# A change to a kernel

A Trainium2 kernel in Tile. Each change is traced through the code before it is run; then its result is given, and at the end why.

## The inputs

From the reference program:

~~~python
D_MODEL = 1024
BATCH = 1
SEQ = 512
DEPTH = 2
HEAD_DIM = 64
A_HEADS = 4
DILATED_PATTERNS = ((128, 1), (512, 4), (2048, 16))
WIN_BLOCK = 64
B_HEADS = 8
MLA_Q_LORA = 384
MLA_KV_LORA = 256
MLA_NOPE = 64
MLA_ROPE = 32
MLA_V = 64
ROPE_THETA = 10000.0
C_HEADS = 4
DIFF_QK = 32
DIFF_V = 64
D_FF = 2816
QUERY_BLOCK = 128
EPS = 1e-6
NEG_INF = -1e30
A_COLS = 3 * A_HEADS * HEAD_DIM
B_COLS = MLA_Q_LORA + MLA_KV_LORA + MLA_ROPE
C_COLS = 2 * (C_HEADS * 2 * DIFF_QK) + C_HEADS * DIFF_V
N_IN = A_COLS + B_COLS + C_COLS
D_MIX = A_HEADS * HEAD_DIM + B_HEADS * MLA_V + C_HEADS * DIFF_V
kernel_name = "hybrid_dilated_mla_diff_macaron_encoder"
_drawn_inputs = setup_inputs
def setup_inputs(seed: int = 0) -> dict:
    key = jax.random.key(seed)
    ks = iter(jax.random.split(key, 32))
    f32 = jnp.float32
    def dense(shape, fan_in):
        return jax.random.normal(next(ks), shape, f32) * (fan_in ** -0.5)
    def gain(shape):
        return 1.0 + 0.02 * jax.random.normal(next(ks), shape, f32)
    return {
        "x": jax.random.normal(next(ks), (BATCH, SEQ, D_MODEL), f32),
        "positions": jnp.broadcast_to(jnp.arange(SEQ, dtype=jnp.int32), (BATCH, SEQ)),
        "ffn1_norm": gain((DEPTH, D_MODEL)),
        "ffn1_w_gate": dense((DEPTH, D_MODEL, D_FF), D_MODEL),
        "ffn1_w_up": dense((DEPTH, D_MODEL, D_FF), D_MODEL),
        "ffn1_w_down": dense((DEPTH, D_FF, D_MODEL), D_FF),
        "mix_norm": gain((DEPTH, D_MODEL)),
        "w_in": dense((DEPTH, D_MODEL, N_IN), D_MODEL),
        "mla_q_norm": gain((DEPTH, MLA_Q_LORA)),
        "mla_w_uq": dense((DEPTH, MLA_Q_LORA, B_HEADS * (MLA_NOPE + MLA_ROPE)), MLA_Q_LORA),
        "mla_kv_norm": gain((DEPTH, MLA_KV_LORA)),
        "mla_w_ukv": dense((DEPTH, MLA_KV_LORA, B_HEADS * (MLA_NOPE + MLA_V)), MLA_KV_LORA),
        "diff_lambda_q1": 0.1 * jax.random.normal(next(ks), (DEPTH, DIFF_QK), f32),
        "diff_lambda_k1": 0.1 * jax.random.normal(next(ks), (DEPTH, DIFF_QK), f32),
        "diff_lambda_q2": 0.1 * jax.random.normal(next(ks), (DEPTH, DIFF_QK), f32),
        "diff_lambda_k2": 0.1 * jax.random.normal(next(ks), (DEPTH, DIFF_QK), f32),
        "diff_head_norm": gain((DEPTH, DIFF_V)),
        "w_out": dense((DEPTH, D_MIX, D_MODEL), D_MIX),
        "ffn2_norm": gain((DEPTH, D_MODEL)),
        "ffn2_w_gate": dense((DEPTH, D_MODEL, D_FF), D_MODEL),
        "ffn2_w_up": dense((DEPTH, D_MODEL, D_FF), D_MODEL),
        "ffn2_w_down": dense((DEPTH, D_FF, D_MODEL), D_FF),
        "final_norm": gain((D_MODEL,)),
    }
def setup_inputs(seed=0):
    import zlib
    import numpy as np
    out = dict(_drawn_inputs(seed))
    spreads = {}
    factors = {'ffn1_norm': 4.17,
     'mix_norm': 2.944,
     'mla_q_norm': 8.0,
     'mla_kv_norm': 8.0,
     'diff_lambda_k2': 4.032,
     'diff_head_norm': 5.375,
     'ffn2_norm': 5.408,
     'final_norm': 2.741}
    for name, (base, spread) in spreads.items():
        noise = np.random.default_rng([zlib.crc32(name.encode()), seed]).standard_normal(out[name].shape)
        drawn = base * np.exp(spread * noise) if base else spread * noise
        out[name] = __import__('jax').numpy.asarray(drawn.astype(out[name].dtype))
    for name, factor in factors.items():
        out[name] = (out[name] * factor).astype(out[name].dtype)
    return out
~~~

## The kernel

This version passes the check below. Parts that the changes do not touch are left out, as marked.

~~~python
import heapq
import math
from contextlib import ExitStack
from functools import partial
import numpy as np
import concourse.bass as bass
import concourse.tile as tile
from concourse import mybir
F32 = mybir.dt.float32
F32R = mybir.dt.float32r
I32 = mybir.dt.int32
AF = mybir.ActivationFunctionType
ALU = mybir.AluOpType
AX = mybir.AxisListType
P = 128
D = 1024
S = 512
DEPTH = 2
DFF = 2816
# ... lines 20 to 26 stand in the diff
CUT = 288
A_SLOPE = [2.0 ** -(2 * i + 1) for i in range(4)]
C_SLOPE = [2.0 ** -(2 * i + 2) for i in range(4)]
BIG = 3.0e38
G_F1, G_MIX, G_F2, G_FIN, G_Q, G_KV, G_DH = 0, 16, 32, 48, 56, 62, 66
NG = 68
C_ID, C_BONES, C_ONES, C_INV, C_SGN, C_CSC, C_ASC = 0, 128, 256, 384, 385, 386, 388
NCONST = 390
class Base:
    def __init__(self, pool, shape, dtype, name, n):
        self.pool, self.shape, self.dtype, self.name, self.n = pool, list(shape), dtype, name, n
        self.log = []
        self.users = 0
        self.tile = self.place = None
class View:
    def __init__(self, base, box, shape, cuts, plain=True):
        self.base, self.box, self.shape, self.cuts, self.plain = base, box, shape, cuts, plain
    def __getitem__(self, idx):
        if not isinstance(idx, tuple):
            idx = (idx,)
        box, shape = list(self.box), []
        dim = 0
        for d, n in enumerate(self.shape):
            i = idx[d] if d < len(idx) else slice(None)
            if isinstance(i, int):
                lo, hi = i, i + 1
            else:
                lo, hi, _ = i.indices(n)
                shape.append(len(range(*i.indices(n))))
            if self.plain:
                a = self.dims[d] if hasattr(self, "dims") else d
                box[a] = (box[a][0] + lo, box[a][0] + hi)
        v = View(self.base, box, shape, self.cuts + [lambda t: t[idx]], self.plain)
        if self.plain:
            dims = self.dims if hasattr(self, "dims") else list(range(len(self.shape)))
            v.dims = [a for d, a in enumerate(dims) if not (d < len(idx) and isinstance(idx[d], int))]
            if any(isinstance(i, slice) and i.step not in (None, 1) for i in idx):
                v.plain = False
        return v
    def _same(self, cut, shape=None, plain=None):
        v = View(self.base, self.box, self.shape if shape is None else shape, self.cuts + [cut],
                 self.plain if plain is None else plain)
# ... lines 69 to 71 left out
    def bitcast(self, dt):
        return self._same(lambda t: t.bitcast(dt))
    def rearrange(self, pattern, shape, **kw):
        return self._same(lambda t: t.rearrange(pattern, **kw), shape, False)
    def broadcast_to(self, shape):
        return self._same(lambda t: t.broadcast_to(shape), shape, False)
    def real(self):
        t = self.base.tile
        for c in self.cuts:
            t = c(t)
        return t
    def free(self):
        n = 1
# ... lines 85 to 90 stand in the diff
def overlap(a, b):
    return all(x[0] < y[1] and y[0] < x[1] for x, y in zip(a, b))
class Engine:
    def __init__(self, rec, name, nc_eng):
        self.rec, self.name, self.nc_eng = rec, name, nc_eng
    def __getattr__(self, what):
        fn = getattr(self.nc_eng, what)
        def record(*args, after=(), **kw):
            return self.rec.add(self.name, what, fn, args, kw, after)
        return record
SETS = {AF.Silu: 1, AF.Exp: 2, AF.Ln: 2, AF.Sin: 3}
HOP = {("PE", "ACT"): 140, ("PE", "DVE"): 140, ("ACT", "DVE"): 70, ("DVE", "ACT"): 70, ("ACT", "PE"): 205, ("DVE", "PE"): 200,
       ("POOL", "PE"): 90, ("ACT", "POOL"): 155, ("DVE", "POOL"): 145, ("POOL", "ACT"): 15, ("POOL", "DVE"): 15}
class Recorder:
    def __init__(self, nc, pools, sizes, window):
        self.nc = nc
        self.pools, self.sizes, self.window = pools, sizes, window
        self.ops = []
        self.n = 0
        self.hold = {}
        self.tensor = Engine(self, "PE", nc.tensor)
        self.vector = Engine(self, "DVE", nc.vector)
        self.scalar = Engine(self, "ACT", nc.scalar)
        self.gpsimd = Engine(self, "POOL", nc.gpsimd)
        self.sync = Engine(self, "DMA", nc.sync)
    def tile(self, pool, shape, dtype, name):
        self.n += 1
        b = Base(pool, shape, dtype, f"{name}_{self.n}", self.n)
        return View(b, [(0, s) for s in shape], list(shape), [])
    def cost(self, eng, what, args, kw, out):
        n = out.free() if isinstance(out, View) else 1
        psum = any(isinstance(a, View) and a.base.pool == "psum" for a in args[1:])
# ... lines 123 to 126 left out
        if eng == "DVE":
            if what in ("tensor_copy", "tensor_scalar") and not psum:
# ... lines 129 to 131 left out
            return 65 + 1.05 * n + (64 if any(isinstance(a, View) and a.free() == 1 for a in args[1:]) else 0), 60
        if eng == "ACT":
            if what == "preload_act_table_set":
                return 1283, 0
            t = (55 if psum else 95) + 0.835 * n
# ... lines 137 to 145 stand in the diff
        o.prio, o.hold = o.idx, self.hold
        views = [a for a in list(args) + list(kw.values()) if isinstance(a, View)]
        out = args[0] if args and isinstance(args[0], View) else None
        o.writes = [v for v in (out, kw.get("accum_out")) if v is not None]
        if eng == "DMA" and out is None:
            out = next(iter(views))
        o.reads = [v for v in views if not any(v is w for w in o.writes)] + list(after)
        o.dur, o.lat = self.cost(eng, what, args, kw, out)
        o.func = 2 if what == "preload_act_table_set" else SETS.get(args[2], 0) if what == "activation" else 0
        deps = set()
        for v in o.reads:
            for i, box, w in v.base.log:
                if w and overlap(box, v.box):
                    deps.add(i)
        for v in o.writes:
            for i, box, w in v.base.log:
                if overlap(box, v.box):
                    deps.add(i)
# ... lines 164 to 166 left out
        for v in o.reads:
            v.base.log.append((o.idx, v.box, False))
        for v in o.writes:
            inside = lambda box: all(y[0] <= x[0] and x[1] <= y[1] for x, y in zip(box, v.box))
            v.base.log = [e for e in v.base.log if not inside(e[1])] if v.plain else v.base.log
            v.base.log.append((o.idx, v.box, True))
        o.deps = deps
        self.ops.append(o)
        return o
    def spans(self):
        first, last = {}, {}
# ... lines 178 to 181 left out
        load = {p: np.zeros(len(self.ops) + 1, np.int32) for p in self.sizes}
# ... lines 183 to 187 left out
    def schedule(self):
# ... lines 189 to 192 left out
        for o in ops:
            waits[o.idx] = len(o.deps)
            for i in o.deps:
                outs[i].append(o.idx)
        load, first, last = self.spans()
# ... lines 198 to 200 left out
        left = {}
# ... lines 202 to 205 left out
        done = [False] * len(ops)
        oldest = 0
        table = 0
        order = []
        for o in ops:
            if not waits[o.idx]:
# ... lines 212 to 214 left out
        while nleft:
            while releases and releases[0][0] <= t:
                _, k, pool, n = heapq.heappop(releases)
# ... lines 218 to 299 left out
        return order
    def issue(self):
        for o in self.schedule():
            for b in o.bases.values():
                if b.tile is None:
                    kw = {} if b.place is None else {"tag": f"{b.pool}{b.place}"}
                    b.tile = self.pools[b.pool].tile(b.shape, b.dtype, name=b.name, **kw)
            real = lambda a: a.real() if isinstance(a, View) else a
            o.fn(*[real(a) for a in o.args], **{k: real(a) for k, a in o.kw.items()})
def slowly(steps, n):
    for _ in steps:
        for _ in range(n):
            yield
def finish(steps):
    while True:
# ... lines 315 to 318 left out
class Kern:
    def __init__(self, ctx, tc, io, out):
        self.nc = tc
        self.io = io
        self.out = out
        self.n = 0
        self.nd, self.ba = [], [[] for _ in range(4)]
        self.running = []
    def name(self, s):
        self.n += 1
        return f"{s}_{self.n}"
    def slot(self, s, dt=F32, parts=P):
# ... lines 331 to 341 stand in the diff
        return self.nc.tile("psum", [P, S], F32, s)
    def col(self, s, n=1):
        return self.nc.tile("small", [P, n], F32, s)
    def start(self, steps):
        self.running.append(steps)
    def tick(self):
        for g in list(self.running):
            if next(g, 1):
                self.running.remove(g)
    def ticking(self, steps):
        for _ in steps:
            self.tick()
    def settle(self):
        while self.running:
# ... lines 356 to 367 stand in the diff
    def load_piece(self, n):
# ... lines 369 to 380 stand in the diff
            nc.gpsimd.dma_start(t[:, 1], b[0], accum_op=ALU.add)
        elif kind == "b":
            nc.sync.dma_start(t[:, 1], b[3])
        else:
            nc.sync.dma_start(t[:, 0], b[2])
            nc.gpsimd.dma_start(t[:, 0], b[3], accum_op=ALU.add)
            nc.sync.dma_start(t[:, 1], b[1])
        return t
    def split_piece(self, n):
        nc = self.nc
# ... lines 391 to 419 stand in the diff
        mm = partial(self.nc.tensor.matmul, **kw)
        mm(ps, a[0], b[0], start=first, stop=False)
        mm(ps, a[0], b[1], start=False, stop=False)
        mm(ps, a[1], b[0], start=False, stop=last)
    class Norm:
        pass
    def norm_chunk(self, nm, src, gain, last):
        nc = self.nc
        lo = None
        if gain is not None and nm.fold:
            self.start(self.norm_fold(nm, src, gain, nm.n))
            nm.n += 1
        elif gain is not None:
            lo = self.norm_split(nm, src, gain)
        sq = self.slot("sq")
        nc.scalar.activation(sq, src, AF.Square)
# ... lines 436 to 438 left out
        if nm.acc is None:
            nm.acc = sq
        else:
            nc.gpsimd.tensor_tensor(nm.acc, nm.acc, sq, ALU.add)
# ... lines 443 to 447 left out
    def norm_split(self, nm, src, gain):
        nc = self.nc
        hi, lo = self.pair("xg")
        nc.scalar.activation(hi, src, AF.Copy, scale=gain)
        nm.xg.append((hi, lo))
        return lambda: nc.vector.scalar_tensor_tensor(lo, src, gain, hi.bitcast(F32), ALU.mult, ALU.subtract)
    def norm_fold(self, nm, src, gain, m):
        nc = self.nc
        left, right = slice(0, HS), slice(HS, S)
        g = self.slot("xg")
        nm.xg[m] = g
        nc.scalar.activation(g, src, AF.Copy, scale=gain)
# ... lines 460 to 481 left out
        t, fac, g1 = nm.t[m], nm.fac[m], nm.xg[m]
# ... lines 483 to 493 left out
        nc.scalar.copy(h, t34)
        if not nm.plain:
            nc.vector.tensor_tensor(vl, g, vh.bitcast(F32), ALU.subtract)
        yield
        nc.vector.tensor_tensor(l2, t[:, right], h2.bitcast(F32), ALU.subtract)
        nc.vector.tensor_tensor(l, t34, h.bitcast(F32), ALU.subtract)
        fac["21"], fac["22"] = (vh[:, left], vl[:, left]), (vh[:, right], vl[:, right])
        fac["T3"], fac["T4"] = (h[:, left], l[:, left]), (h[:, right], l[:, right])
    def new_norm(self, dim=D, table=False, fold=False):
        nm = Kern.Norm()
        nm.fold, nm.fac, nm.t, nm.plain, nm.n = fold, {}, {}, None, 0
        nm.xg, nm.acc, nm.r, nm.rc, nm.dim, nm.table = {} if fold else [], None, None, None, dim, table
        return nm
    def rstd_steps(self, acc, ones, dim, parts=P):
        nc = self.nc
        hi, lo = self.pair("ss")
        nc.scalar.copy(hi, acc)
        yield
        nc.vector.scalar_tensor_tensor(lo, acc, EPS * dim / parts, hi.bitcast(F32), ALU.add, ALU.subtract)
        yield
        ps = self.ps("ssq")
        nc.tensor.matmul(ps, ones, hi, start=True, stop=False)
        nc.tensor.matmul(ps, ones, lo, start=False, stop=True)
        yield
        y = self.slot("y")
        nc.scalar.activation(y, ps, AF.Ln, scale=1.0 / dim)
        nc.scalar.activation(y, y, AF.Exp, scale=-0.5)
        yield
        t = self.slot("nt")
        nc.vector.scalar_tensor_tensor(t, y, -0.5, y, ALU.mult, ALU.mult)
        nc.vector.scalar_tensor_tensor(t, ps, 1.0 / dim, t, ALU.mult, ALU.mult)
        r = self.slot("r")
# ... lines 526 to 532 stand in the diff
            yield
            (eng or nc.vector).tensor_tensor(lo, src, hi.bitcast(F32), ALU.subtract)
        else:
            nc.scalar.activation(hi, src, AF.Copy, scale=scale)
            yield
            nc.vector.scalar_tensor_tensor(lo, src, scale, hi.bitcast(F32), ALU.mult, ALU.subtract)
        return hi, lo
    def rcol_steps(self, nm):
        nc = self.nc
        while nm.r is None:
# ... lines 543 to 545 left out
        ps = self.ps("rc")
# ... lines 547 to 551 left out
        nm.rc = c
    def setup(self, blocks):
        nc, io = self.nc, self.io
        warm = self.slot("warm")
        nc.vector.memset(warm, 0.0)
        ps = self.ps("warm")
        for n in (S, S, P):
            nc.tensor.matmul(ps[:, 0:n], warm[:, 0:P], warm[:, 0:n], start=True, stop=True)
        self.gains = nc.tile("keep", [P, NG], F32, "gains")
# ... lines 561 to 573 stand in the diff
            nc.sync.dma_start(x[k], io["xT"][:, k, :])
            if k == 0:
                nc.sync.dma_start(self.gains, io["gains"])
            g = self.gains_cols(G_F1, k)
            xh, xl = self.pair("xg")
            nc.scalar.activation(xh, x[k], AF.Copy, scale=g)
# ... lines 580 to 588 stand in the diff
        self.cst = cst
        rep = nc.tile("keep", [P, 256], F32R, "rep")
        nc.vector.tensor_copy(rep, cst[:, C_BONES:C_BONES + 256])
        self.bones = rep[:, 0:P]
        self.ones = rep[:, P:2 * P]
        for k in range(KD):
            self.start(self.norm_chunk(nm, x[k], None, k == KD - 1))
        def fold():
# ... lines 597 to 599 left out
        self.start(fold())
        return nm
    def setup_angles(self):
        nc, io = self.nc, self.io
        cst = self.cst
        self.posr = nc.tile("keep", [P, S], I32, "posr")
        nc.sync.dma_start(self.posr, io["pos"].partition_broadcast(P))
        self.posc = nc.tile("keep", [P, QC], I32, "posc")
        nc.sync.dma_start(self.posc, io["posc"])
        ang = self.slot("ang")
        nc.vector.tensor_copy(ang, self.posr)
        nc.vector.tensor_scalar(ang, ang, cst[:, C_INV:C_INV + 1], None, ALU.mult)
        kk = self.slot("kk")
        magic = 1.5 * 2.0 ** 23
        nc.vector.tensor_scalar(kk, ang, 1.0 / (2 * math.pi), magic, ALU.mult, ALU.add)
        nc.vector.tensor_scalar(kk, kk, magic, None, ALU.subtract)
        c1 = 6.28125
        c2 = float(np.float32(np.floor((2 * math.pi - c1) * 2.0 ** 21) / 2.0 ** 21))
        c3 = 2 * math.pi - c1 - c2
        for c in (c1, c2, c3):
            nc.vector.scalar_tensor_tensor(ang, kk, -c, ang, ALU.mult, ALU.add)
        lim = 3.1415925
        nc.vector.tensor_scalar(ang, ang, lim, -lim, ALU.min, ALU.max)
        self.sinT = nc.tile("keep", [P, S], F32, "sinT")
        self.cosT = nc.tile("keep", [P, S], F32, "cosT")
# ... lines 625 to 628 left out
        nc.vector.tensor_scalar(self.cosT, kk, -2.0, 1.0, ALU.mult, ALU.add)
    def setup_bias(self, q):
        nc = self.nc
        d, f, nd = self.slot("di", I32), self.slot("df"), self.slot("nd")
        nc.gpsimd.tensor_tensor(d, self.posr, self.posc[:, q:q + 1].broadcast_to([P, S]), ALU.subtract)
# ... lines 634 to 637 left out
        t = nc.tile("dram", [P, S], F32, f"nd{q}")
        nc.sync.dma_start(t, nd)
        self.nd.append(t)
        for h in range(4):
            b = self.slot("bi")
            nc.sync.dma_start(b, self.io["lncm"][h, :, q, :])
            yield
            nc.gpsimd.tensor_tensor(b, b, nd, ALU.add)
            t = nc.tile("dram", [P, S], F32, f"ba{h}_{q}")
            nc.sync.dma_start(t, b)
            self.ba[h].append(t)
    def setup_all(self):
        self.setup_angles()
        for q in range(QC):
            yield
# ... lines 653 to 701 stand in the diff
        self.product(pss[0], w[0], nm.plain, range(KD - 1), 0, KD - 1)
        w.append(self.weight())
# ... lines 704 to 729 stand in the diff
        nc.vector.tensor_tensor(lo, t, hi.bitcast(F32), ALU.subtract)
    def down_steps(self, nm, m, ps, x, after):
        nc = self.nc
        t = self.slot("dt")
        nc.vector.scalar_tensor_tensor(t, ps, 0.5, nm.r, ALU.mult, ALU.mult)
        nc.vector.tensor_tensor(x, x, t, ALU.add)
        if after is None:
            nc.sync.dma_start(self.xd[m], x)
            return
        self.x[m] = x
        yield
# ... lines 741 to 754 stand in the diff
            x = {}
            def load_x(m):
                if m < KD:
                    x[m] = self.slot("x")
                    nc.sync.dma_start(x[m], xs[m])
            load_x(0)
            load_x(1)
            for m in range(KD):
                load_x(m + 2)
                if final and half == 1 and m == KD - 1:
                    self.x[m] = x[m]
# ... lines 766 to 774 stand in the diff
        c = slice(qc * P, (qc + 1) * P)
        for i, (q, k) in enumerate(terms):
            self.nc.tensor.matmul(ps, q[:, c], k, start=i == 0, stop=i == len(terms) - 1)
        return ps
    def stack(self, s, parts):
        t = self.slot(s, F32R)
        n = 0
        for src in parts:
            m = src.shape[0]
            self.nc.sync.dma_start(t[n:n + m].bitcast(F32), src.bitcast(F32))
            n += m
        return t[0:n]
    def biased_max(self, ps, bias, scale):
        p, nm = self.slot("p"), self.col("nm")
        self.nc.vector.tensor_tensor_reduce(p, ps, bias, -scale, BIG, ALU.add, ALU.min, accum_out=nm)
        return p, p, nm, -1.0
    def plain_max(self, ps):
        nm = self.col("nm")
        self.nc.vector.tensor_reduce(nm, ps, AX.X, ALU.max, negate=True)
        return None, ps, nm, 1.0
    def exp(self, e):
        p, src, nm, scale = e
        if p is None:
            p = self.slot("p")
        s = self.col("s")
        self.nc.scalar.activation(p, src, AF.Exp, bias=nm, scale=scale, accum_out=s)
        return p, s
    def new_pt(self):
        return (self.bigt("pth", [P, QC, S], F32R), self.bigt("ptl", [P, QC, S], F32R))
    def turn(self, u, pt):
        nc = self.nc
        ps = self.ps("tr")
# ... lines 807 to 811 left out
    def turned_hi(self, u):
        hi, lo, src = u["t"]
        self.nc.scalar.copy(hi, src)
    def turned_lo(self, u):
        hi, lo, src = u["t"]
# ... lines 817 to 819 left out
        ps = self.ps("av")
# ... lines 821 to 829 left out
    def put_v(self, v, kc, ps, rc):
        nc = self.nc
        src = ps.rearrange("p (a e c) -> p a e c", [P, 2, 2, 64], e=2, c=64)
        dst = v[:, :, kc, :].rearrange("p a (f c) -> p a f c", [P, 2, 4, 64], f=4)
        hi = dst[:, :, 0:4:3, :]
        lo = dst[:, :, 1:3, :]
        nc.scalar.activation(hi, src, AF.Copy, scale=rc)
# ... lines 837 to 840 left out
    def mix_blocks(self, l):
        io = self.io
# ... lines 843 to 851 left out
    def project(self, nm, act, cols=P):
        w = self.weight()
        ps = self.ps("pj")
# ... lines 855 to 875 left out
        hi, lo = self.pair(s)
# ... lines 877 to 900 left out
    def mix(self, l, nm, after):
        nc, io = self.nc, self.io
# ... lines 903 to 905 left out
        def stack_c(t, side):
            def act(x):
                hl = yield from self.split_steps(x, "cs", self.cst[:, C_CSC + t:C_CSC + t + 1] if side == "q" else None)
# ... lines 909 to 915 left out
        def stack_a(t, side):
            def act(x):
                hl = yield from self.split_steps(x, "as", self.cst[:, C_ASC + t:C_ASC + t + 1] if side == "q" else None)
# ... lines 919 to 964 left out
        def fill():
# ... lines 966 to 1019 left out
        def head_a(h):
            def load(u):
# ... lines 1022 to 1027 left out
        def head_c(h):
            pr, odd = divmod(h, 2)
            def load(u):
# ... lines 1031 to 1062 left out
        def prep_pair(pr):
# ... lines 1064 to 1070 left out
            qe = self.slot("qe")
# ... lines 1072 to 1078 left out
            ke = self.slot("ke")
            nc.vector.tensor_tensor(ke, ps, nkv.r, ALU.mult)
            sq, sk = self.split_steps(qe, "qe", eng=nc.gpsimd), self.split_steps(ke, "ke", eng=nc.gpsimd)
# ... lines 1082 to 1084 left out
            qe, ke = finish(sq), finish(sk)
# ... lines 1086 to 1102 left out
        def post(u):
            kind, pr = u["pair"]
# ... lines 1105 to 1121 left out
            into = None
            if kind == "b":
                if pr % 2 == 0:
                    bt["mx"] = self.bigt("mx", [P, 2, 2, S], F32R)
                into = bt["mx"][:, pr % 2, 0], bt["mx"][:, pr % 2, 1]
            mixed[k] = yield from self.split_steps(o, "mx", eng=None if kind == "c" else nc.gpsimd, into=into)
        pairs = [("c", 0), ("c", 1), ("a", 0), ("a", 1)] + [("b", i) for i in range(4)]
        units = []
        for kind, pr in pairs:
# ... lines 1131 to 1137 left out
        at = lambda j: units[j] if 0 <= j < n else None
# ... lines 1139 to 1175 left out
        order = T["order"]
# ... lines 1177 to 1191 left out
            ps = self.ps("po")
# ... lines 1193 to 1199 left out
    def run(self):
        nc, g = self.nc, self.gains_cols
        blocks = []
        self.slow = set()
# ... lines 1204 to 1208 left out
        nm = self.setup(blocks)
# ... lines 1210 to 1218 left out
        for l in range(DEPTH):
# ... lines 1220 to 1225 left out
            if l + 1 < DEPTH:
# ... lines 1227 to 1230 left out
    def finale(self, nm):
        nc = self.nc
        last = KD - 1
        gain = [self.gains_cols(G_FIN, k) for k in range(KD)]
        sums = []
        halves = [slice(0, CUT), slice(CUT, S)]
        def after(m):
            sq = self.slot("sq")
# ... lines 1239 to 1241 left out
            if m:
                (nc.gpsimd if m < last - 2 else nc.vector).tensor_tensor(sums[0], sums[0], sq, ALU.add)
            else:
                sums.append(sq)
            if m == last - 2:
                nc.scalar.preload_act_table_set("natural_log_exp_and_others", after=[sq])
            if m == last - 1:
                yield
                hi, lo = self.pair("ss")
                nc.scalar.copy(hi, sums[0])
                nc.vector.scalar_tensor_tensor(lo, sums[0], EPS * D / P, hi.bitcast(F32), ALU.add, ALU.subtract)
                yield
                sums[:] = [self.ps("ssq") for _ in halves]
                for ps, hv in zip(sums, halves):
# ... lines 1256 to 1270 stand in the diff
                nc.vector.scalar_tensor_tensor(t[:, hv], ps[:, hv], 0.5, nm.r[:, hv], ALU.mult, ALU.mult)
                nc.vector.tensor_tensor(x[:, hv], x[:, hv], t[:, hv], ALU.add)
                nc.scalar.activation(sq[:, hv], x[:, hv], AF.Square)
                nc.tensor.matmul(ssq[:, hv], self.cst[:, C_ONES:C_ONES + P], sq[:, hv], start=False, stop=True)
                nc.scalar.activation(y[:, hv], ssq[:, hv], AF.Ln, scale=1.0 / D)
                nc.scalar.activation(y[:, hv], y[:, hv], AF.Exp, scale=-0.5)
                nc.vector.scalar_tensor_tensor(nt[:, hv], y[:, hv], -0.5, y[:, hv], ALU.mult, ALU.mult)
                nc.vector.scalar_tensor_tensor(nt[:, hv], ssq[:, hv], 1.0 / D, nt[:, hv], ALU.mult, ALU.mult)
                nc.vector.scalar_tensor_tensor(r[:, hv], nt[:, hv], 1.5, y[:, hv], ALU.add, ALU.mult)
            outs = [self.bigt("out", [P, 4, S]) for _ in range(2)]
            for hv in halves:
                for k in range(KD):
                    o, x = outs[k // 4][:, k % 4, hv], self.x[k][:, hv]
                    if k < last:
                        (nc.gpsimd if k in (0, 2) else nc.vector).tensor_tensor(o, x, r[:, hv], ALU.mult)
                    else:
                        nc.vector.scalar_tensor_tensor(o, x, gain[k], r[:, hv], ALU.mult, ALU.mult)
                    if k % 2:
                        nc.sync.dma_start(self.out[:, k - 1:k + 1, hv], outs[k // 4][:, k % 4 - 1:k % 4 + 1, hv])
# ... lines 1290 to 1297 stand in the diff
        pool = lambda name, bufs, **kw: ctx.enter_context(tc.tile_pool(name=name, bufs=bufs, **kw))
        pools = {"keep": pool("keep", 1)}
        for name in SIZES:
            pools[name] = pool(name, 1, **({"space": bass.MemoryType.PSUM} if name == "psum" else {}))
        pools["dram"] = pool("dram", 1, space=bass.MemoryType.DRAM)
        rec = Recorder(tc.nc, pools, SIZES, WINDOW)
        Kern(None, rec, io, out).run()
        rec.issue()
def host_layout(inp):
    f = {k: np.asarray(v) for k, v in inp.items()}
    ca = np.ascontiguousarray
    a = {}
    a["xT"] = ca(f["x"][0].T.reshape(KD, P, S).transpose(1, 0, 2))
    pos = f["positions"].astype(np.int32, copy=False)
    a["pos"] = ca(pos.reshape(1, S))
    a["posc"] = ca(pos.reshape(QC, P).T)
    def gu(w):
# ... lines 1315 to 1321 stand in the diff
    a["wf"] = ca(np.stack([w[..., c:c + P] for c in feats], axis=1))
    a["wva"] = ca(np.concatenate([w[..., 512:768], w[..., 1408:1440]], axis=-1))
    a["wvc"] = ca(w[..., 1952:2208])
    uq = f["mla_w_uq"].reshape(DEPTH, 3, P, 8, 96)
    nope = uq[..., :64].reshape(DEPTH, 3, P, 4, P)
    rope = uq[..., 64:].reshape(DEPTH, 3, P, 2, P)
    a["wuq"] = ca(np.concatenate([nope, rope], axis=3).transpose(0, 2, 3, 1, 4))
    ukv = f["mla_w_ukv"].reshape(DEPTH, 2, P, 8, 128)
    a["wkvn"] = ca(ukv[..., :64].reshape(DEPTH, 2, P, 4, P).transpose(0, 2, 3, 1, 4))
    a["wkvv"] = ca(ukv[..., 64:].reshape(DEPTH, 2, P, 512).transpose(0, 2, 1, 3))
    a["wo"] = ca(f["w_out"].reshape(DEPTH, KD, P, KD, P).transpose(0, 3, 2, 1, 4))
    def cols(v):
        return v.reshape(-1, P).T
    dh = f["diff_head_norm"]
    a["gains"] = ca(np.concatenate([
        cols(f["ffn1_norm"]), cols(f["mix_norm"]), cols(f["ffn2_norm"]), cols(f["final_norm"]),
        cols(f["mla_q_norm"]), cols(f["mla_kv_norm"]), np.concatenate([dh, dh], axis=1).T], axis=1))
    a["lams"] = ca(np.concatenate([f["diff_lambda_q1"], f["diff_lambda_k1"],
                                   f["diff_lambda_q2"], f["diff_lambda_k2"]], axis=1))
    c = np.zeros((P, NCONST), np.float32)
    p = np.arange(P)
    c[:, C_ID:C_ID + P] = np.eye(P)
    c[:, C_BONES:C_BONES + P] = (p[:, None] // 64) == (p[None, :] // 64)
    c[:, C_ONES:C_ONES + P] = 1.0
    inv = np.float32(10000.0) ** (-np.arange(16, dtype=np.float32) / np.float32(16))
    c[:, C_INV] = inv[p % 16]
    c[:, C_SGN] = np.where(p % 32 < 16, -1.0, 1.0)
# ... lines 1349 to 1352 left out
    d = np.abs(np.arange(S)[:, None] - np.arange(S)[None, :])
# ... lines 1354 to 1358 left out
def kernel(**inputs):
# ... lines 1360 to 1362 left out
    arrays, io = {}, {}
    for name, a in host_layout(inputs).items():
        arrays[f"in_{name}_dram"] = a
        io[name] = nc.dram_tensor(f"in_{name}_dram", a.shape, mybir.dt.from_np(a.dtype), kind="ExternalInput").ap()
# ... lines 1367 to 1372 left out
~~~

## The check

Each version is built for the chip and then run in the instruction-level simulator with its race detector on. The run must end, and the outputs must be finite and agree with the reference within bounds. A version can fail by a data race, a semaphore race, a deadlock, NaN or inf, wrong values, a read of memory that it has not written, or a refusal by the build. The simulator fills memory that was never written with NaN and refuses most reads of bytes that still belong to an earlier tile. Tile gives a tile its slot at its first write; tiles of one tag take their slots in the order in which the code first writes them, while other ready work may be reordered; a deadlock over slots is found when the kernel is built. The race detector takes semaphore waits and drains, with what follows from them, as order. Queue order serves between TensorE's matmuls and transposes, except in the row-tile case below; on another engine it does not order a compute instruction's write after an earlier compute instruction's read, whatever the distance. It also counts as data races, when nothing orders them, two engines on one PSUM bank and 32-partition quadrant, reads included; two matmuls from different row tiles of one tiling mode into one bank and quadrant; and two Pool instructions in which different Q7 cores both read or both write the same 16 partitions, the cores being counted from each operand's start partition. A wait on an engine's compute instruction covers its earlier compute instructions. Most reads of SBUF or PSUM bytes last written under another tensor's name are refused, padding included.

## Change 1, to the kernel above

~~~diff
--- before.py
+++ after.py
@@ -20,7 +20,7 @@
 KD = D // P
 QC = S // P
 NJ = DFF // P
-HJ = NJ // 2
+NH = (12, 10)
 HD = KD // 2
 HS = S // 2
 EPS = 1e-6
@@ -85,6 +85,11 @@
         for s in self.shape[1:]:
             n *= s
         return n
+class Rows:
+    def __init__(self, n, tiles):
+        self.n, self.tiles = n, tiles
+    def __getitem__(self, idx):
+        return self.tiles[idx[1] // self.n][(idx[0], idx[1] % self.n) + tuple(idx[2:])]
 class Op:
     __slots__ = ("idx", "eng", "fn", "args", "kw", "dur", "lat", "reads", "writes", "deps", "waits", "outs",
                  "start", "end", "func", "prio", "bases", "hold", "who")
@@ -137,9 +142,9 @@
             return t + (180 if "accum_out" in kw else 93 if isinstance(kw.get("scale"), View) else 0), 60
         if eng == "POOL":
             if what == "dma_start":
-                return 1000, 3000
+                return 900, 4200
             return (120 + 1.08 * n if what == "tensor_scalar" else 145 + 2.11 * n), 60
-        return max(650, out.shape[0] * 4 * n / 360), 2000
+        return max(650, out.shape[0] * 4 * n / 360), 2600
     def add(self, eng, what, fn, args, kw, after):
         o = Op()
         o.idx, o.eng, o.fn, o.args, o.kw = len(self.ops), eng, fn, args, kw
@@ -331,11 +336,13 @@
         return self.nc.tile("slots", [parts, S], dt, s)
     def pair(self, s):
         return self.slot(s + "h", F32R), self.slot(s + "l", F32R)
-    def duo(self, s, shape=(P, 2, S), dt=F32R):
-        return self.nc.tile("duo", list(shape), dt, s)
-    def dpair(self, s):
-        t = self.duo(s)
-        return t[:, 0], t[:, 1]
+    def rows(self, s, shape, dt=F32R):
+        n = 1
+        for d in shape[2:]:
+            n *= d
+        n = min(S // n, shape[1])
+        return Rows(n, [self.nc.tile("slots", [P, min(n, shape[1] - i)] + list(shape[2:]), dt, s)
+                        for i in range(0, shape[1], n)])
     def bigt(self, s, shape, dt=F32):
         return self.nc.tile("big", shape, dt, s)
     def ps(self, s):
@@ -356,12 +363,16 @@
             self.tick()
     def stream(self, blocks):
         self.pieces = []
+        self.loads = []
         for n, b in enumerate(blocks):
+            at = len(self.pieces)
             if isinstance(b, tuple):
-                b = [b[1][:, i // 2, HD * (i % 2):HD * (i % 2) + HD] for i in range(4)]
-                self.pieces += [(kind, b) for kind in "abcd"]
+                bs = [[w[:, i // 2, HD * (i % 2):HD * (i % 2) + HD] for i in range(4)] for w in b]
+                self.pieces += [(kind, b) for kind in "abcd" for b in bs]
+                self.loads += [at + i for i in (0, 1, 4, 5, 2, 3, 6, 7)]
             else:
                 self.pieces.append(("slow" if n in self.slow else "", b))
+                self.loads.append(at)
         self.raw = {}
         self.halves = {}
         self.nload = self.nsplit = self.nget = 0
@@ -369,12 +380,13 @@
         nc = self.nc
         kind, b = self.pieces[n]
         if kind in ("", "slow"):
-            t = self.duo("wr", b.shape, F32)
-            nc.sync.dma_start(t, b)
+            t = self.rows("wr", b.shape, F32)
+            for i, a in enumerate(t.tiles):
+                nc.sync.dma_start(a, b[:, t.n * i:t.n * i + a.shape[1]])
             return t
         if kind == "d":
             return None
-        t = self.duo("wr", (P, 2, HD, P), F32)
+        t = self.rows("wr", (P, 2, HD, P), F32)
         if kind == "a":
             nc.sync.dma_start(t[:, 0], b[0])
             nc.sync.dma_start(t[:, 1], b[2])
@@ -391,29 +403,36 @@
         kind = self.pieces[n][0]
         t = self.raw[n]
         if kind == "b":
-            nc.vector.tensor_tensor(t[:, 0], self.raw[n + 1][:, 0], self.raw[n - 1][:, 0], ALU.add)
+            nc.vector.tensor_tensor(t[:, 0], self.raw[n + 2][:, 0], self.raw[n - 2][:, 0], ALU.add)
         elif kind == "d":
-            t = self.duo("wr", (P, 1, HD, P), F32)
-            nc.vector.tensor_tensor(t[:, 0], self.raw[n - 2][:, 0], self.raw[n - 1][:, 1], ALU.add)
-        hi, lo = self.duo("wh", t.shape), self.duo("wl", t.shape)
-        nc.scalar.copy(hi, t)
-        (nc.gpsimd if kind == "slow" else nc.vector).tensor_tensor(lo, t, hi.bitcast(F32), ALU.subtract)
+            t = self.rows("wr", (P, 1, HD, P), F32)
+            nc.vector.tensor_tensor(t[:, 0], self.raw[n - 4][:, 0], self.raw[n - 2][:, 1], ALU.add)
+        hi, lo = (Rows(t.n, [self.nc.tile("slots", a.shape, F32R, s) for a in t.tiles]) for s in ("wh", "wl"))
+        for a, h, l in zip(t.tiles, hi.tiles, lo.tiles):
+            nc.scalar.copy(h, a)
+            (nc.gpsimd if kind == "slow" else nc.vector).tensor_tensor(l, a, h.bitcast(F32), ALU.subtract)
         self.halves[n] = (hi, lo)
     def advance(self, ahead=1):
-        while self.nload < len(self.pieces) and self.nload < self.nget + T["load"]:
-            self.raw[self.nload] = self.load_piece(self.nload)
+        while self.nload < len(self.pieces):
+            n = self.loads[self.nload]
+            if self.nload >= self.nget + T["load" if self.pieces[n][0] in tuple("abcd") else "plainload"]:
+                break
+            if n not in self.raw:
+                self.raw[n] = self.load_piece(n)
             self.nload += 1
-        fold = self.pieces[min(self.nget, len(self.pieces) - 1)][0] in "abcd" and self.pieces[self.nget][0]
-        while self.nsplit < self.nload and self.nsplit < self.nget + 1 + (T["split"] if fold else ahead):
-            if self.pieces[self.nsplit][0] == "b" and self.nload < self.nsplit + 2:
-                break
-            if self.nsplit not in self.halves:
-                self.split_piece(self.nsplit)
+        fold = self.pieces[self.nget][0] in tuple("abcd")
+        while self.nsplit < len(self.pieces) and self.nsplit < self.nget + 1 + (T["split"] if fold else ahead):
+            n = self.nsplit
+            if n not in self.halves:
+                kind = self.pieces[n][0]
+                if any(m not in self.raw for m in ((n, n + 2) if kind == "b" else (n,))):
+                    break
+                self.split_piece(n)
             self.nsplit += 1
     def weight(self, ahead=1):
         self.advance(ahead)
         w = self.halves.pop(self.nget)
-        self.raw.pop(self.nget - 3, None)
+        self.raw.pop(self.nget - 6, None)
         self.nget += 1
         return w
     def mm3(self, ps, a, b, first, last, **kw):
@@ -526,7 +545,7 @@
         nc.vector.scalar_tensor_tensor(r, t, 1.5, y, ALU.add, ALU.mult)
         return r
     def split_steps(self, src, s, scale=None, eng=None, into=None):
-        hi, lo = into or (self.pair(s) if s in ("qe", "ke") else self.dpair(s))
+        hi, lo = into or (self.pair(s))
         nc = self.nc
         if scale is None:
             nc.scalar.copy(hi, src)
@@ -561,13 +580,13 @@
         nm = self.new_norm(table=True, fold=True)
         self.stream(blocks)
         src = self.pieces[0][1]
-        t = self.duo("wr", src.shape, F32)
-        hi, lo = self.duo("wh", t.shape), self.duo("wl", t.shape)
-        def part(c):
-            nc.sync.dma_start(t[:, c], src[:, c])
-            nc.scalar.copy(hi[:, c], t[:, c])
-            nc.vector.tensor_tensor(lo[:, c], t[:, c], hi[:, c].bitcast(F32), ALU.subtract)
-        part(slice(0, 2))
+        t, hi, lo = self.rows("wr", src.shape, F32), self.rows("wh", src.shape), self.rows("wl", src.shape)
+        def part(i, c):
+            a, h, l = (v.tiles[i][:, c] for v in (t, hi, lo))
+            nc.sync.dma_start(a, src[:, HD * i + c.start:HD * i + c.stop])
+            nc.scalar.copy(h, a)
+            nc.vector.tensor_tensor(l, a, h.bitcast(F32), ALU.subtract)
+        part(0, slice(0, 2))
         x = [self.slot("x") for _ in range(KD)]
         nm.plain = []
         for k in range(KD):
@@ -580,9 +599,9 @@
             nc.vector.scalar_tensor_tensor(xl, x[k], g, xh.bitcast(F32), ALU.mult, ALU.subtract)
             nm.plain.append((xh, xl))
             if k == 0:
-                part(slice(2, KD))
+                part(0, slice(2, HD))
+                part(1, slice(0, HD))
         self.raw[0], self.halves[0] = t, (hi, lo)
-        self.nload = self.nsplit = 1
         cst = nc.tile("keep", [P, NCONST], F32, "cst")
         nc.sync.dma_start(cst, io["consts"])
         self.ident = cst[:, C_ID:C_ID + P]
@@ -653,49 +672,74 @@
             yield from self.setup_bias(q)
     def ffn_blocks(self, l, f):
         out = []
-        for h in range(2):
-            for j in range(HJ):
-                w = self.io["wgu"][l, f, h * HJ + j]
-                out += [w[:, 0], w[:, 1]] if (l, f, h) == (0, 0, 0) and j < T["plain"] else [("gu", w)]
+        for h, n in enumerate(NH):
+            at = sum(NH[:h])
+            for j in range(at, at + n, 2):
+                w = [self.io["wgu"][l, f, j + i] for i in range(2)]
+                out += [v[:, i] for v in w for i in range(2)] if (l, f, j) == (0, 0, 0) else [tuple(w)]
             for m in range(KD):
-                out.append(self.io["wdn"][l, f, h, m, :, 0:6])
-                out.append(self.io["wdn"][l, f, h, m, :, 6:11])
+                out += [self.io["wdn"][l, f, m, :, k:min(k + 4, at + n)] for k in range(at, at + n, 4)]
         return out
     def product(self, ps, w, rhs, ks, first, last, i0=0):
         for k in ks:
             self.mm3(ps, (w[0][:, k - i0, :], w[1][:, k - i0, :]), rhs[k], k == first, k == last)
             if k % 2:
                 self.tick()
-    def folded(self, ps, w, i, nm, fac, first):
-        for k in range(HD):
-            while fac not in nm.fac.get(k, ()):
-                self.tick()
-            self.mm3(ps[:, 0:HS], (w[0][:, i, k, :], w[1][:, i, k, :]), nm.fac[k][fac],
-                     first and k == 0, k == HD - 1, skip_group_check=not first)
-        self.tick()
-    def gate_up(self, nm, hi, lo):
-        nc = self.nc
-        left, right = slice(0, HS), slice(HS, S)
+    def folded(self, ps, ws, i, nm, fac, new):
+        for n, w in enumerate(ws):
+            for k in range(HD):
+                while fac not in nm.fac.get(k, ()):
+                    self.tick()
+                self.mm3(ps[:, HS * n:HS * n + HS], (w[0][:, i, k, :], w[1][:, i, k, :]), nm.fac[k][fac],
+                         new and n == k == 0, k == HD - 1, skip_group_check=not (new and n == 0))
+            self.tick()
+    def gate_up(self, nm, hi, lo, tiles, done):
+        nc = self.nc
         r1, r7, r2 = (self.ps("gu") for _ in range(3))
-        s1, s2, u, t = (self.slot(n) for n in ("s1", "s2", "u", "t1"))
-        w = self.weight()
+        s1, s7, s2, ul, ur, tl = (self.slot(n) for n in ("s1", "s7", "s2", "u", "u", "t1"))
+        two = lambda: [self.weight(), self.weight()]
+        w = two()
         self.folded(r1, w, 0, nm, "11", True)
-        nc.scalar.copy(s1[:, left], r1[:, left])
+        nc.scalar.copy(s1, r1)
         self.folded(r7, w, 1, nm, "T3", True)
-        nc.scalar.copy(s1[:, right], r7[:, left])
-        w = self.weight()
+        nc.scalar.copy(s7, r7)
+        w = two()
         self.folded(r1, w, 0, nm, "T2", False)
-        nc.scalar.copy(s2[:, left], r1[:, left])
+        nc.scalar.copy(s2, r1)
         self.folded(r7, w, 1, nm, "T4", False)
-        nc.vector.tensor_tensor(u[:, left], r7[:, left], s2[:, left], ALU.add)
-        w = self.weight()
+        nc.vector.tensor_tensor(ul, r7, s2, ALU.add)
+        w = two()
         self.folded(r1, w, 0, nm, "T1", False)
-        nc.vector.tensor_tensor(u[:, right], r1[:, left], s1[:, right], ALU.add)
+        nc.vector.tensor_tensor(ur, r1, s7, ALU.add)
         self.folded(r2, w, 1, nm, "21", True)
-        nc.vector.tensor_tensor(t[:, left], r2[:, left], s1[:, left], ALU.add)
-        w = self.weight()
+        nc.vector.tensor_tensor(tl, r2, s1, ALU.add)
+        w = two()
         self.folded(r1, w, 0, nm, "22", False)
-        self.start(self.gate_steps(nm, r1, t, u, hi, lo))
+        self.start(self.gate_steps(nm, (tl, r1), (ul, ur), hi, lo, tiles, done))
+    def gate_steps(self, nm, t, u, hi, lo, tiles, done):
+        nc = self.nc
+        by_tile = lambda a: a.rearrange("p (j s) -> p j s", [P, 2, HS], j=2)
+        while nm.r is None:
+            yield
+        tl, r1 = t
+        tr = self.slot("t1")
+        r = by_tile(nm.r)
+        for h, (a, b) in reversed(list(enumerate(((tl, tl), (tr, r1))))):
+            nc.vector.tensor_tensor(by_tile(a), by_tile(b), r[:, h:h + 1].broadcast_to([P, 2, HS]), ALU.mult)
+        yield
+        nc.scalar.activation(tl, tl, AF.Silu)
+        nc.scalar.activation(tr, tr, AF.Silu)
+        yield
+        for h, a in enumerate((tl, tr)):
+            nc.vector.scalar_tensor_tensor(a, u[h], -1.0, a, ALU.mult, ALU.mult)
+        yield
+        half = [slice(0, HS), slice(HS, S)]
+        for h, a in enumerate((tl, tr)):
+            nc.scalar.copy(hi[:, :, half[h]], by_tile(a))
+        yield
+        for h, a in enumerate((tl, tr)):
+            nc.vector.tensor_tensor(lo[:, :, half[h]], by_tile(a), hi[:, :, half[h]].bitcast(F32), ALU.subtract)
+        done.update(tiles)
     def gate_up_plain(self, nm, hi, lo):
         w = [self.weight()]
         pss = [self.ps("gu"), self.ps("gu")]
@@ -704,26 +748,17 @@
         self.product(pss[1], w[1], nm.plain, range(KD - 1), 0, KD - 1)
         for g in range(2):
             self.product(pss[g], w[g], nm.plain, [KD - 1], 0, KD - 1)
-        self.start(self.gate_steps(nm, pss[0], None, pss[1], hi, lo))
-    def gate_steps(self, nm, r1, t, u, hi, lo):
-        nc = self.nc
-        left, right = slice(0, HS), slice(HS, S)
+        self.start(self.gate_steps_plain(nm, pss, hi, lo))
+    def gate_steps_plain(self, nm, pss, hi, lo):
+        nc = self.nc
         while nm.r is None:
             yield
-        plain = t is None
-        if plain:
-            t = self.slot("t1")
-            nc.vector.tensor_tensor(t, r1, nm.r, ALU.mult)
-        else:
-            nc.vector.tensor_tensor(t[:, right], r1[:, left], nm.r[:, right], ALU.mult)
-            nc.vector.tensor_tensor(t[:, left], t[:, left], nm.r[:, left], ALU.mult)
+        t = self.slot("t1")
+        nc.vector.tensor_tensor(t, pss[0], nm.r, ALU.mult)
         yield
         nc.scalar.activation(t, t, AF.Silu)
         yield
-        if plain:
-            nc.vector.tensor_tensor(t, u, t, ALU.mult)
-        else:
-            nc.vector.scalar_tensor_tensor(t, u, -1.0, t, ALU.mult, ALU.mult)
+        nc.vector.tensor_tensor(t, pss[1], t, ALU.mult)
         yield
         nc.scalar.copy(hi, t)
         yield
@@ -741,14 +776,20 @@
         yield from after(m)
     def ffn(self, nm, xs, after, task=None, final=None):
         nc = self.nc
-        for half in range(2):
+        for half, nh in enumerate(NH):
             hh = [self.bigt("hh", [P, 4, S], F32R) for _ in range(3)]
             hl = [self.bigt("hl", [P, 4, S], F32R) for _ in range(3)]
-            h = [(hh[k // 4][:, k % 4, :], hl[k // 4][:, k % 4, :]) for k in range(HJ)]
-            for j in range(HJ):
+            h = [(hh[k // 4][:, k % 4, :], hl[k // 4][:, k % 4, :]) for k in range(nh)]
+            done = {0, 1} if nm.plain and half == 0 else set()
+            for j in range(0, nh, 2):
                 if j == 4 and task and half == 0:
                     self.start(slowly(task, 6))
-                (self.gate_up_plain if nm.plain and half == 0 and j < T["plain"] else self.gate_up)(nm, *h[j])
+                if nm.plain and half == j == 0:
+                    self.gate_up_plain(nm, *h[0])
+                    self.gate_up_plain(nm, *h[1])
+                else:
+                    self.gate_up(nm, hh[j // 4][:, j % 4:j % 4 + 2, :], hl[j // 4][:, j % 4:j % 4 + 2, :], (j, j + 1),
+                                 done)
             if half == 1:
                 nm.xg = nm.fac = nm.t = nm.plain = None
                 xs = [self.xd[m] for m in range(KD)]
@@ -766,9 +807,11 @@
                     final(h)
                     return
                 ps = self.ps("dn")
-                for c in range(2):
+                for c in range(0, nh, 4):
                     w = self.weight()
-                    self.product(ps, w, h, range(6 * c, 6 + 5 * c), 0, HJ - 1, 6 * c)
+                    while not done.issuperset(range(c, min(c + 4, nh))):
+                        self.tick()
+                    self.product(ps, w, h, range(c, min(c + 4, nh)), 0, nh - 1, c)
                 self.start(self.down_steps(nm, m, ps, x[m], after if half == 1 else None))
     def scores(self, terms, qc):
         ps = self.ps("sc")
@@ -1256,15 +1299,15 @@
                     nc.tensor.matmul(ps[:, hv], self.ones, hi[:, hv], start=True, stop=False)
                     nc.tensor.matmul(ps[:, hv], self.ones, lo[:, hv], start=False, stop=False)
         def final(h):
-            ws = [self.weight() for _ in range(2)]
+            ws = [self.weight() for _ in range(0, len(h), 4)]
             x = self.x[last]
             t, sq, y, nt, r = (self.slot(s) for s in ("dt", "sq", "y", "nt", "r"))
             for i, hv in enumerate(halves):
                 ps = self.ps("dn")
-                for k in range(HJ):
-                    w = ws[k // 6]
-                    self.mm3(ps[:, hv], (w[0][:, k % 6, :], w[1][:, k % 6, :]), [a[:, hv] for a in h[k]],
-                             k == 0, k == HJ - 1)
+                for k in range(len(h)):
+                    w = ws[k // 4]
+                    self.mm3(ps[:, hv], (w[0][:, k % 4, :], w[1][:, k % 4, :]), [a[:, hv] for a in h[k]],
+                             k == 0, k == len(h) - 1)
                     self.tick()
                 self.settle()
                 ssq = sums[i]
@@ -1290,8 +1333,8 @@
         self.ffn(nm, self.xd, after, final=final)
     def gains_cols(self, base, k):
         return self.gains[:, base + k:base + k + 1]
-T = {'plain': 2, 'load': 6, 'split': 2, 'offs': (1, 3, 5, 6), 'fill': (3, 3, 3, 2, 2, 2, 1), 'v': 18, 'pairs': (22, 32, 40), 'tl': 1, 'po': 2, 'grp': 2, 'yst': 2, 'pool': (4, 5, 11, 17, 19, 21, 23, 25), 'cstt': 3, 'psc': 0, 'order': (0, 6, 1, 3, 7, 4, 2, 5)}
-SIZES = {'slots': 49, 'duo': 13, 'big': 6, 'psum': 8, 'small': 24}
+T = {'load': 14, 'split': 4, 'plainload': 6, 'offs': (1, 3, 5, 6), 'fill': (3, 3, 3, 2, 2, 2, 1), 'v': 18, 'pairs': (22, 32, 40), 'tl': 1, 'po': 2, 'grp': 2, 'yst': 2, 'pool': (4, 5, 11, 17, 19, 21, 23, 25), 'cstt': 3, 'psc': 0, 'order': (0, 6, 1, 3, 7, 4, 2, 5)}
+SIZES = {'slots': 75, 'big': 6, 'psum': 8, 'small': 24}
 WINDOW = {'PE': 600, 'ACT': 250, 'DVE': 400, 'POOL': 1200, 'DMA': 250}
 def emit(tc, io, out):
     with ExitStack() as ctx, tc.manual_schedule():
@@ -1315,7 +1358,7 @@
         return w.reshape(DEPTH, KD, P, NJ, P).transpose(0, 3, 2, 1, 4)
     a["wgu"] = ca(np.stack([np.stack([gu(f[n + "_w_gate"]), gu(f[n + "_w_up"])], axis=3)
                             for n in ("ffn1", "ffn2")], axis=1))
-    a["wdn"] = ca(np.stack([f[n + "_w_down"].reshape(DEPTH, 2, HJ, P, KD, P).transpose(0, 1, 4, 3, 2, 5)
+    a["wdn"] = ca(np.stack([f[n + "_w_down"].reshape(DEPTH, NJ, P, KD, P).transpose(0, 3, 2, 1, 4)
                             for n in ("ffn1", "ffn2")], axis=1))
     w = f["w_in"].reshape(DEPTH, KD, P, -1).transpose(0, 2, 1, 3)
     feats = [0, 128, 256, 384] + [768 + P * i for i in range(5)] + [1440 + P * i for i in range(4)]
~~~

### Trace

1. Hunks in order.
- `HJ` becomes `NH = (12, 10)`.
- `Rows` wraps a list of tiles indexed along dim 1.
- The cost model gets new DMA numbers.
- `duo` and `dpair` go, and `rows` takes tiles from `slots`.
- `stream` interleaves two FFN tiles and adds `loads`. `load_piece`, `split_piece`, `advance` and `weight` follow (offsets 2 and 4, pop 6).
- `split_steps` always uses `pair`.
- `setup` loads its first weight through `part(i, c)`.
- `ffn_blocks`, `folded`, `gate_up` and `gate_steps` work on tile pairs, so each PSUM bank is used over all 512 columns.
- `done` gates the down product.
- `final` takes 3 weights. `T`, `SIZES` and the `wdn` layout change.

2. `rows` shapes.
- For [128,8,128], the inner product is 128 and `n = min(512 // 128, 8)` = 4, giving two [128,4,128] tiles.
- For (P,2,HD,P), the inner product is 512 and n = 1, giving two [128,1,4,128] tiles.
- For width 288, n = 1, one tile per row. For width 256, n = 2.
- `w[0][:, 5, :]` goes to tile 1, row 1.
- `t[:, 1]` of a folded piece is `tiles[1][:, 0]`, shape [128,4,128], which matches `b[0]`.
- Every tile is at most 2 KiB per partition. `Rows` needs an integer second index, and all printed uses give one. The consumers in `mix` are left out.

3. Space. The old pools took 49·2 + 13·4 = 150 KiB and the new one takes 75·2 = 150 KiB. The sum is unchanged, as are `big` and `small`.

4. Piece order. A pair yields a0 a1 b0 b1 c0 c1 d0 d1, indices 0 to 7.
- b0 (2) reads `raw[4]` (c0) and `raw[0]` (a0). b1 (3) reads 5 and 1.
- d0 (6) reads `raw[2]` and `raw[4]`. d1 (7) reads 3 and 5.
- These are the same operands as the old -1, +1, -2 scheme.
- `b` still fills only `t[:, 1]` by DMA. Its `t[:, 0]` is written by the add before the copy reads it.
- `c` fills both rows before its split.

5. Could a needed raw entry be popped? When d1 is split at the latest, `nget` = 7 and pops have reached 7 - 7 = 0, while raw 3 and 5 are wanted. They remain.

6. Could `weight()` find no halves?
- Loads run 0,1,4,5,2,3,6,7.
- b0 at `nget` = 2 needs positions 2 and 4 loaded, and the gate admits positions below 2 + 14.
- d0 at 6 needs position 6.
- A plain piece at n needs position n < n + 6.
- The break in the split loop fires only for a missing raw, and b0 has both 2 and 4 by then.
- Preset piece 0: `nload` starts at 0, `n not in self.raw` skips the reload, and `n not in self.halves` skips the split, all before the pop. Nothing is loaded twice.

7. Does `self.pieces[self.nget]` run past the end? `weight` calls `advance` before incrementing, so `nget` is at most the last index there.

8. `setup` parts. `part(0, 0:2)` loads source rows 0-1, `part(0, 2:4)` loads 2-3 and `part(1, 0:4)` loads 4-7. All eight are written before `halves[0]` is used.

9. Blocks against consumers.
- The first pair emits gate0, up0, gate1, up1, and two `gate_up_plain` calls take two each.
- Half 0 then has five pairs (j = 2..10). Half 1 has five pairs (12..20).
- Each pair takes 8 pieces, and `gate_up` calls `two()` four times.
- Down in half 0 has slices 0:4, 4:8, 8:12. Half 1 has 12:16, 16:20, 20:22, and c runs 0, 4, 8 with the last range(8,10) matching the 2-row piece.
- `final` takes `range(0, 10, 4)`, so 3 weights, indexed `k // 4`.
- The host `wdn` becomes (DEPTH, 2, KD, P, NJ, P), which `[l, f, m, :, k:...]` indexes correctly.

10. PSUM groups in `folded`.
- With new set, n=0,k=0 has start=True and writes columns 0:256. n=1 writes 256:512 with start=False.
- The Trainium skill's page on PSUM says a `first_mm` matmul clears the bits of the whole 2 KiB bank on the quadrants written, and a later matmul without it overwrites where bits are clear. So the n=1 half starts fresh, on disjoint columns.
- T2, T4, T1 and 22 then accumulate on both halves.
- The group check is skipped for n=1, and n=0 still starts and stops properly.

11. Question: can the recorder put an n=1 matmul before the n=0 start? That would lose a partial sum.
- The boxes 0:256 and 256:512 do not overlap, so the printed `overlap` loops add no edge. Lines 164-166, and the picking code in `schedule`, are left out.
- `o.prio = o.idx`, so the start matmul has the lowest priority number in its bank.
- Its weights come from the earlier piece of each pair: a0 before a1 for r1 and r7, c0 before c1 for r2. They are loaded and split first, and both need the same `fac[0]`.
- An inversion would need the later piece ready first. The printed lines show no cause for that, yet none forbids it, so this stays the main risk.

12. Reads between groups. `nc.scalar.copy(s1, r1)` reads the full bank, so it overlaps both halves' later writes and the recorder orders them. Each of r1, r7, r2 is one bank of 512 fp32.

13. Values.
- Old u-left was r7 + s2, u-right r1 + s1-right (the T3 copy), and t-left r2 + s1. The new `ul`, `ur`, `tl` match, with s7 as the T3 copy.
- `tr` comes from r1, as t-right did.
- Columns are now (tile, token in half), and `by_tile` gives [P,2,256].
- `r[:, h:h+1]` of `by_tile(nm.r)` is token half h, broadcast over two tiles. h=0 goes with tl and h=1 with tr.
- `hi[:, :, half[h]]` is [P,2,256] and lands tile j+i, half h. With j even, `j % 4 + 2` is at most 4.

14. Operand rules. Each DVE instruction reads at most one PSUM tensor (r7 with s2, r1 with s7, r2 with s1, r1 with r). Rearranged views keep the full box, so dependencies are only wider.

15. `done`. Down reads of `h[k]` must be recorded after its writes.
- The wait ticks until tiles c..c+3 are present, and the gate generators finish once `nm.r` exists.
- {0, 1} is preset for the plain tiles. Their generators start first and have fewer steps than the pairs', and down chunk 0 also waits for {2, 3}, whose generator has more yields. The plain writes are recorded by then.
- `final` has no check, but m=0 already waited for all ten.

16. Slot deadlock. Raw tiles ahead can reach roughly 14 pieces of two, plus halves of 5 pieces of four, in the shared pool with norm factors and 7 gate slots per pair. That roughly fits 75. The place-assigning lines are left out, but it runs over known slot spans, and no printed cycle appears.

17. Weighing. Indices, shapes, values and space close. The riskiest new access is the n=1 half-bank write without start. It rests on the start matmul's lower `idx` and its earlier weights, together with the bank-wide clear. The forecast is a pass, with wrong values from a reordered start next, then a slot deadlock.

Verdict before the run: it passes the check (chance of passing: 75 in 100).

### Result

The version passed the check.

## Why change 1 passed

A near version read memory that it had not written, or went out of bounds:

~~~text
RuntimeError: Attempt to read data for sbuf tensor hl_537_4044 (id: 800) accessed memory that's potentially conflicting with
  - hh_46_1699 (line 311, 
~~~

From that version to this one (the hunks that bear on the fault; one other is left out):

~~~diff
--- before.py
+++ after.py
@@ -694,5 +694,5 @@
                          new and n == k == 0, k == HD - 1, skip_group_check=not (new and n == 0))
             self.tick()
-    def gate_up(self, nm, hi, lo):
+    def gate_up(self, nm, hi, lo, tiles, done):
         nc = self.nc
         r1, r7, r2 = (self.ps("gu") for _ in range(3))
@@ -716,6 +716,6 @@
         w = two()
         self.folded(r1, w, 0, nm, "22", False)
-        self.start(self.gate_steps(nm, (tl, r1), (ul, ur), hi, lo))
-    def gate_steps(self, nm, t, u, hi, lo):
+        self.start(self.gate_steps(nm, (tl, r1), (ul, ur), hi, lo, tiles, done))
+    def gate_steps(self, nm, t, u, hi, lo, tiles, done):
         nc = self.nc
         by_tile = lambda a: a.rearrange("p (j s) -> p j s", [P, 2, HS], j=2)
@@ -740,4 +740,5 @@
         for h, a in enumerate((tl, tr)):
             nc.vector.tensor_tensor(lo[:, :, half[h]], by_tile(a), hi[:, :, half[h]].bitcast(F32), ALU.subtract)
+        done.update(tiles)
     def gate_up_plain(self, nm, hi, lo):
         w = [self.weight()]
@@ -780,4 +781,5 @@
             hl = [self.bigt("hl", [P, 4, S], F32R) for _ in range(3)]
             h = [(hh[k // 4][:, k % 4, :], hl[k // 4][:, k % 4, :]) for k in range(nh)]
+            done = {0, 1} if nm.plain and half == 0 else set()
             for j in range(0, nh, 2):
                 if j == 4 and task and half == 0:
@@ -787,5 +789,6 @@
                     self.gate_up_plain(nm, *h[1])
                 else:
-                    self.gate_up(nm, hh[j // 4][:, j % 4:j % 4 + 2, :], hl[j // 4][:, j % 4:j % 4 + 2, :])
+                    self.gate_up(nm, hh[j // 4][:, j % 4:j % 4 + 2, :], hl[j // 4][:, j % 4:j % 4 + 2, :], (j, j + 1),
+                                 done)
             if half == 1:
                 nm.xg = nm.fac = nm.t = nm.plain = None
@@ -807,4 +810,6 @@
                 for c in range(0, nh, 4):
                     w = self.weight()
+                    while not done.issuperset(range(c, min(c + 4, nh))):
+                        self.tick()
                     self.product(ps, w, h, range(c, min(c + 4, nh)), 0, nh - 1, c)
                 self.start(self.down_steps(nm, m, ps, x[m], after if half == 1 else None))
~~~

The easiest break is recording order. `Recorder.add` takes a read's dependencies only from writes already in `v.base.log`, so a down matmul recorded before its `hl` write gets no edge to it. This rule comes from the code.

Once `nm.r` exists, `gate_steps` needs five ticks: multiply, Silu, multiply, the `hi` copy, then the `lo` subtract. In half 1 the last pair is tiles 8 and 9. Without the wait, `product` ticks twice for c = 0 and twice for c = 4. At c = 8 only four ticks have passed: `hi` is recorded, `lo` is not, and k = 8 and 9 read both before the next tick. In half 0 the last pair is tiles 10 and 11, and the tick after k = 9 records `lo` just in time.

The near version's message fits: the refused read is of an `hl` tensor, on bytes conflicting with an older `hh` tensor. Tiles 8 and 9 of a second half are the likely place, since the message names no indices. The lines that prevent it are `while not done.issuperset(range(c, min(c + 4, nh))):` with `self.tick()`, fed by `done.update(tiles)` after the last `lo` write. One other hunk between the two versions is left out, so what it changes cannot be read here.

The trace in hindsight. The forecast was right. Step 15 decided it: it saw that down reads must be recorded after the writes, and that `done` enforces this. It did not count the ticks, and step 17 ranked another access as riskiest.

Step 15 is false in "have fewer steps than the pairs'" and "whose generator has more yields": after `nm.r`, both generators yield four times and record `lo` on the fifth tick. The preset `{0, 1}` is safe because those generators start earlier and `tick` advances every running one.

Step 11 rested on the left-out body of `schedule` and lines beside the dependency loops. Step 16 was a rough slot estimate with placement left out. Step 1 is false in "always uses `pair`": `hi, lo = into or (self.pair(s))` still takes `into` where it is given, as for `mx`; this does not change the forecast. The pass settles both doubts for this build and simulator run; a chip run was not run.

To carry over. When a recorder derives dependencies from recording order and writers are generators advanced by ticks, count the ticks between the last writer's start and the first read in the shortest block. Check that a completion flag is set after the final write, here `lo`, and is awaited before that read.
